# A change to a kernel

A Trainium2 kernel in Tile. Each change is traced through the code before it is run; then its result is given, and at the end why.

## The inputs

From the reference program:

~~~python
D_MODEL = 1024
BATCH = 1
SEQ = 512
DEPTH = 2
GRID_W = 64
CTX_LEN = 256
N_BRANCH = 4
BRANCH_W = 512
Q_BLOCK = 128
ROPE_THETA = 10000.0
NEG_INF = -1e30
LN_EPS = 1e-5
RMS_EPS = 1e-6
MLA_HEADS = 8
MLA_Q_RANK = 256
MLA_KV_RANK = 128
MLA_NOPE = 64
MLA_ROPE = 32
MLA_V = 64
MLA_SCALE = (MLA_NOPE + MLA_ROPE) ** -0.5
RWKV_HEADS = 8
RWKV_HEAD = 64
RWKV_W = RWKV_HEADS * RWKV_HEAD
RWKV_W_LORA = 64
RWKV_A_LORA = 64
RWKV_G_LORA = 128
RWKV_GN_EPS = 64e-5
GQA_HEADS = 8
GQA_KV_HEADS = 2
GQA_HEAD = 64
GQA_SCALE = GQA_HEAD ** -0.5
WIN_HEADS = 8
WIN_KV_HEADS = 2
WIN_HEAD = 64
WINDOW = 128
WIN_SCALE = WIN_HEAD ** -0.5
PEER_HEADS = 8
PEER_N_KEYS = 128
PEER_EXPERTS = PEER_N_KEYS * PEER_N_KEYS
PEER_TOPK = 16
PEER_DQ = 128
PEER_BLOCK = 128
DEEPNORM_ALPHA = (2 * DEPTH) ** 0.25
DEEPNORM_BETA = (8 * DEPTH) ** -0.25
MLA_IN = MLA_Q_RANK + MLA_KV_RANK + MLA_ROPE
RWKV_IN = 3 * RWKV_W + 2 * RWKV_W_LORA + 2 * RWKV_A_LORA + RWKV_G_LORA
GATE_IN = N_BRANCH * D_MODEL
~~~

The reference program's inputs, by name, type and shape:

~~~text
x: float32 [1, 512, 1024]
c: float32 [1, 1024]
ctx: float32 [1, 256, 1024]
c_ctx: float32 [1024]
ada_w: float32 [2, 1024, 6144]
ada_b: float32 [2, 6144]
w_in: float32 [2, 1024, 7968]
mla_q_norm: float32 [2, 256]
mla_kv_norm: float32 [2, 128]
mla_w_uq: float32 [2, 256, 768]
mla_w_ukv: float32 [2, 128, 1024]
rwkv_mu: float32 [2, 2, 1920]
rwkv_w0: float32 [2, 2, 512]
rwkv_w2: float32 [2, 2, 64, 512]
rwkv_a0: float32 [2, 2, 512]
rwkv_a2: float32 [2, 2, 64, 512]
rwkv_g2: float32 [2, 128, 512]
rwkv_k_k: float32 [2, 512]
rwkv_k_a: float32 [2, 512]
rwkv_r_k: float32 [2, 8, 64]
rwkv_ln_g: float32 [2, 512]
rwkv_ln_b: float32 [2, 512]
gqa_q_norm: float32 [2, 64]
gqa_k_norm: float32 [2, 64]
win_sink: float32 [2, 8]
w_branch: float32 [2, 4, 512, 1024]
w_out: float32 [2, 1024, 1024]
ln1_g: float32 [2, 1024]
ln1_b: float32 [2, 1024]
peer_wq: float32 [2, 1024, 1024]
peer_keys: float32 [2, 8, 2, 128, 64]
peer_u: float32 [2, 16384, 1024]
peer_v: float32 [2, 16384, 1024]
ln2_g: float32 [2, 1024]
ln2_b: float32 [2, 1024]
~~~

## The kernel

This version passes the check below. Parts that the changes do not touch are left out, as marked.

~~~python
import math
from contextlib import ExitStack
import concourse.bass as bass
import concourse.tile as tile
from concourse import mybir
from concourse._compat import with_exitstack
F32 = mybir.dt.float32
F32R = mybir.dt.float32r
BF = mybir.dt.bfloat16
U32 = mybir.dt.uint32
AF = mybir.ActivationFunctionType
OP = mybir.AluOpType
AX = mybir.AxisListType
PSUM = bass.MemoryType.PSUM
DRAM = bass.MemoryType.DRAM
P = 128
D = 1024
DC = 8
TL = 512
TC = 256
T = TL + TC
# ... lines 22 to 32 left out
NE = 128
GT = 32
GATHER = (1, 1)
LAG = 24
# ... lines 37 to 41 left out
C_ID, C_ONE, C_IND, C_GMF, C_GMB, C_WMP, C_WMN, C_IOTA, C_SMF = [i * 128 for i in range(9)]
# ... lines 43 to 52 left out
def tile_backbone(ctx: ExitStack, tc: tile.TileContext, I, out, taps=None, upto=99):
    nc = tc.nc
    sy, ac, ve, gp, pe = nc.sync, nc.scalar, nc.vector, nc.gpsimd, nc.tensor
    cnt = [0]
    def nm(s):
        cnt[0] += 1
        return f"{s}_{cnt[0]}"
# ... lines 60 to 64 left out
        if taps is not None and name in taps:
# ... lines 66 to 83 left out
    iota = cst[:, C_IOTA:C_IOTA + P]
# ... lines 85 to 115 left out
    gdr = dram.tile([24, P, NE, GT], F32, name="gdr")
    ascr = dram.tile([NE, P, T], F32, name="ascr")
# ... lines 118 to 124 left out
    def split(pool, src, shape, tag, bufs=None, heng=None, leng=None):
        kw = {} if bufs is None else {"bufs": bufs}
        H = pool.tile(shape, F32R, name=nm(tag + "H"), tag=tag + "H", **kw)
        L = pool.tile(shape, F32R, name=nm(tag + "L"), tag=tag + "L", **kw)
        splitH(heng or ac, H, src)
        (leng or ve).tensor_tensor(L, src, H.bitcast(F32), op=OP.subtract)
        return H, L
    def mm_acc(outs, lhs, rhs, nk):
        for k in range(nk):
            lH, lL = lhs(k)
            rH, rL = rhs(k)
            for a, (lw, rw) in enumerate(((lH, rH), (lH, rL), (lL, rH))):
                for o, lo, hi in outs:
                    pe.matmul(o, lw, rw[:, lo:hi], start=(k == 0 and a == 0), stop=(k == nk - 1 and a == 2))
    def c3(x):
        return x.rearrange("p (c t) -> p c t", t=CH)
    def tr(o, i, n=P):
        pe.transpose(o, i, ident[:n, :n])
    wp = ctx.enter_context(tp(name="wp", bufs=2))
    def view(t, shape):
        if len(shape) == 2:
            return t[:, :shape[1]]
        return t[:, :shape[1] * shape[2]].rearrange("p (a b) -> p a b", b=shape[2])
    def wraw(src, shape, ring=None, bufs=None):
        raw = view((ring or wp).tile([P, 1024], F32, name=nm("wr"), tag="wr", bufs=bufs), shape)
# ... lines 150 to 152 left out
    def wtile(src, shape, pool=None, ring=None):
        pool = pool or wp
        raw = wraw(src, shape, ring)
        H = view(pool.tile([P, 1024], F32R, name=nm("wH"), tag="wH"), shape)
        L = view(pool.tile([P, 1024], F32R, name=nm("wL"), tag="wL"), shape)
        with tc.high_priority():
            ac.copy(H, raw)
            lsplit[0] = ve.tensor_tensor(L, raw, H.bitcast(F32), op=OP.subtract)
        return H, L
    lsplit = [None]
    sc32 = cons.tile([P, DC, 32], F32, name="sc32")
    ve.memset(sc32, 0.0)
    def ada_round(l, r, ps, sb, ring=None):
# ... lines 166 to 176 left out
        pt = ps.tile([P, 512], F32, name="pl")
# ... lines 178 to 191 left out
        ps = es.enter_context(tp(name="adaps", bufs=2, space=PSUM))
# ... lines 193 to 200 left out
        sl, sc = ExitStack(), ExitStack()
        pl = sl.enter_context(tp(name=f"xlat{l}", bufs=1, side="right"))
        pc = sc.enter_context(tp(name=f"xctx{l}", bufs=1, side="right"))
        return sl, sc, [[p.tile([P, DC, n], F32R, name=nm("X")) for _ in range(2)] for p, n in ((pl, TL), (pc, TC))]
    xlat, xctx, X = xtiles(0)
    for l in range(DEPTH):
        last = l == DEPTH - 1
        TN = TL if last else T
        NB = TN // P
        src_x = I["xc"] if l == 0 else xscr
        (XLH, XLL), (XCH, XCL) = X
        with xlat:
            T3B = 12
            with xctx, ExitStack() as e1:
# ... lines 215 to 244 left out
                with ExitStack() as er:
# ... lines 246 to 259 left out
                    def feature(f, m):
                        W = wload(I["w_rwkv"][l, f], [P, DC, P])
                        pw = psw.tile([P, 1024], F32, name="pw")
# ... lines 263 to 277 left out
                        pw = psw.tile([P, 1024], F32, name="pw")
# ... lines 279 to 353 left out
                        pb = psw.tile([P, 1024], F32, name="pw")
# ... lines 355 to 360 left out
                        pv = psw.tile([P, 1024], F32, name="pw")
# ... lines 362 to 373 left out
                    for hp in range(4):
# ... lines 375 to 384 left out
                        late = [lambda v=v, hp=hp: values(hp, v), prepare(hp, r, k, v, kk, rt)]
# ... lines 386 to 424 left out
                def rope(dst, x, b, nh, hd):
# ... lines 426 to 432 left out
                    t4 = t2.rearrange("p h (i two) -> p h i two", two=2)
# ... lines 434 to 437 left out
                def latent(nat):
                    st = s1.tile([P, 6, 2], F32, name="mst")
# ... lines 440 to 464 left out
                def heads(br, nat):
                    ac.dma_start(vscr[br], nat[:, :, 640:768])
                    if br == 0:
                        st = s1.tile([P, 6, 10], F32, name="gst")
# ... lines 469 to 487 left out
                        pw = psw.tile([P, 1024], F32, name="pw")
# ... lines 489 to 497 left out
                def gate_chunk(f, lat, cx, pp, dst):
                    W = wload(I["w_gate"][l, f], [P, DC, P])
                    pw = pp.tile([P, 1024], F32, name="pw")
# ... lines 501 to 529 left out
            with ExitStack() as e2:
                rw = e2.enter_context(tp(name=f"rw{l}", bufs=1))
                psw = e2.enter_context(tp(name=f"s2w{l}", bufs=2, space=PSUM))
                psg = e2.enter_context(tp(name=f"s2g{l}", bufs=1, space=PSUM))
# ... lines 534 to 538 left out
                NDb = rw.tile([P, 32, 32], F32, name="ND")
# ... lines 540 to 548 left out
                class Halves:
# ... lines 550 to 555 left out
                    def load(self, rows, src, first):
                        t = self.t[(0 if first else 1) ^ self.d][rows]
                        if self.d:
                            sy.dma_start(t, src(6, 12) if first else src(0, 6))
                        elif first:
                            sy.dma_start(t[:, 0:4], src(8, 12))
                            sy.dma_start(t[:, 4:6], src(0, 2))
                        else:
                            sy.dma_start(t, src(2, 8))
# ... lines 565 to 576 left out
                def rwkv_pair(hp, loaded):
                    AR, BK, UV = loaded
                    PCs = [pcs[:, hp, d, :] for d in range(2)]
                    X = rw.tile([P, 32, 32], F32, name=nm("X"), tag="X", bufs=1)
# ... lines 581 to 583 left out
                    for d in range(2):
                        for q in (range(3), (2, 1, 0))[d]:
                            pg = psw.tile([P, 1024], F32, name="pw")
# ... lines 587 to 599 left out
                    W = rw.tile([P, 32, 32], F32, name=nm("W"), tag="W", bufs=1)
# ... lines 601 to 636 left out
                    pz = psw.tile([P, 1024], F32, name="pw")
# ... lines 638 to 646 left out
                    po = psw.tile([P, 1024], F32, name="pw")
# ... lines 648 to 659 left out
                    for s in range(NCH):
# ... lines 661 to 663 left out
                        pt = psg.tile([P, 512], F32, name="pg")
# ... lines 665 to 671 left out
                            p0s = psw.tile([P, 2, 512], F32, name="pw", tag="pw")
# ... lines 673 to 678 left out
                        pu = psc.tile([P, 512], F32, name="pc")
# ... lines 680 to 704 left out
                            py = psw.tile([P, 2, 512], F32, name="pw", tag="pw")
# ... lines 706 to 727 left out
                    nb = NB
# ... lines 729 to 742 left out
                    pt = psw.tile([P, 1024], F32, name="pw")
# ... lines 744 to 750 left out
                    pg2 = psw.tile([P, 1024], F32, name="pw")
# ... lines 752 to 756 left out
                def gate_lat(f):
                    H, L = wtile(I["w_gate"][l, f], [P, DC, P])
# ... lines 759 to 781 left out
        LH = [(0, TN // 2), (TN // 2, TN)]
        def dh(n):
            return [(0, 256), (256, n)] if n > 512 else [(0, n)]
        def mean_mm(pm, z, c, lo, hi):
            pe.matmul(pm[:, :hi - lo], ones, z[:, c, lo:hi], start=(c == 0), stop=(c == DC - 1))
        def fold(pool, go, bo, m, kshift, kscale):
            G2 = pool.tile([P, DC, 2], F32, name=nm("G2"), tag="G2")
            B2 = pool.tile([P, DC, 2], F32, name=nm("B2"), tag="B2")
            sc = m[:, kscale * 8:kscale * 8 + 8, :]
# ... lines 791 to 794 left out
        def layer_norm(pool, psv, pm, z, lo, hi, go, bo, dst, GB=None, dests=None, nat=None):
            n = hi - lo
            nb = n // P
# ... lines 798 to 808 left out
            st = pool.tile([P, 8], F32, name=nm("lnst"), tag="lnst", bufs=2)[:, :2 * nb]
# ... lines 810 to 816 left out
            for c in range(DC):
                zc = z[:, c, lo:hi]
                ve.tensor_tensor(zc, zc, pr[:, :n], op=OP.mult)
                if GB is not None:
                    h = lt("hx")
                    for a, b, s in segs(lo, hi):
                        H, L = dests(c, a, b, s)
# ... lines 824 to 828 left out
                    if nat is not None:
                        for b0, t in nat:
                            if lo <= b0 < hi:
                                pt = psv.tile([P, 512], F32, name="pv")
# ... lines 833 to 836 left out
        def gather(rows, tab, ix):
            gp.indirect_dma_start(out=rows, out_offset=None, in_=tab,
                                  in_offset=bass.IndirectOffsetOnAxis(ap=ix, axis=0))
        NY = GATHER[l]
        ND = NB - NY
        TD = ND * P
        NG = TD // GT
        with ExitStack() as ep:
            bigp = ep.enter_context(tp(name=f"big{l}", bufs=1))
            gat = ep.enter_context(tp(name=f"gat{l}", bufs=1))
            def big():
                return bigp.tile([P, DC * TN], F32, name=nm("big"), tag="big")
            gix = [gat.tile([P, P], U32, name=f"gix{y}") for y in range(NY)]
            gcw = [gat.tile([P, P], F32, name=f"gcw{y}") for y in range(NY)]
            hn = [gat.tile([P, D], F32, name=f"hn{y}") for y in range(NY)]
            acc = big().rearrange("p (c t) -> p c t", c=DC)
            with ExitStack() as e3:
# ... lines 854 to 860 left out
                def merge(i, first, Y, ps=None):
                    YH, YL = Y
                    for dp in range(DC // 2):
                        H, L = wtile(I["w_branch"][l, i, dp], [P, 8, P])
# ... lines 865 to 881 left out
                def attend(pool, q, kx, vx, scale, h, o, o0, ranges, masks, sink):
# ... lines 883 to 885 left out
                    S = psw.tile([P, 1024], F32, name="pw")
# ... lines 887 to 904 left out
                    pt = pool.tile([P, T], F32, name=nm("pt"), tag="pt", bufs=3)
# ... lines 906 to 920 left out
                def branch(bi, pool, qget, kget, vget, scale, window, sinks):
                    YH, YL = ytiles()
                    for hp in range(4):
                        for lo, hi, s in streams_l:
                            o = pso.tile([P, 512], F32, name="po")
                            for b in range(lo // P, hi // P):
                                for h in (2 * hp, 2 * hp + 1):
# ... lines 928 to 930 left out
                                    elif window:
# ... lines 932 to 934 left out
                                        if b > 0:
                                            masks.append((512 - nl, wmp))
                                        if b < 3:
                                            masks.append((512 - P, wmn))
                                    else:
                                        rg = [(0, 0, TL), (512, TL, TC)]
                                    attend(pool, qget(h, b), kget(h), vget(h), scale, h, o, b * P - lo, rg, masks,
                                           None if sinks is None else sinks[:, h:h + 1])
                            ac.copy(YH[:, hp, lo:hi], o[:, :hi - lo])
                            ve.tensor_tensor(YL[:, hp, lo:hi], o[:, :hi - lo], YH[:, hp, lo:hi].bitcast(F32),
                                             op=OP.subtract)
                    if taps is not None and f"y{bi}{l}" in taps:
                        tap(f"y{bi}{l}", YH.bitcast(F32))
                    return YH, YL
                yraw = yp.tile([P, 4, TN], F32, name=nm("yraw"), tag="YH")
                YB = ytiles()
                for hp in range(4):
                    ac.dma_start(yraw[:, hp, :], ybscr[:, hp, :TN])
                    ac.copy(YB[0][:, hp, :], yraw[:, hp, :])
                    ve.tensor_tensor(YB[1][:, hp, :], yraw[:, hp, :], YB[0][:, hp, :].bitcast(F32), op=OP.subtract)
                with ExitStack() as em:
                    ml = em.enter_context(tp(name=f"ml{l}", bufs=1))
                    qT = ml.tile([P, 8, TN], F32, name="qT")
                    kT = ml.tile([P, 8, T], F32, name="kT")
                    vm = ml.tile([P, 6, 512], F32, name="vm")
                    with ExitStack() as em2:
# ... lines 961 to 965 left out
                        sy.dma_start(dT, mlascr)
                        sy.dma_start(uq, I["w_uq"][l].rearrange("(c p) n -> p c n", p=P))
                        sy.dma_start(ukv, I["w_ukv"][l])
                        sy.dma_start(kr, krscr)
                        for b in range(6):
                            ts = slice(b * P, (b + 1) * P)
                            for nme in ("q", "k") if b < NB else ("k",):
                                pw = psw.tile([P, 1024], F32, name="pw")
                                x = m2.tile([P, 8, 96], F32, name=nm("xqk"), tag="xqk", bufs=2)
                                if nme == "q":
# ... lines 976 to 980 left out
                                    if b < 4:
                                        ac.copy(x[:, :, :64], p3[:, :, :64])
# ... lines 983 to 987 left out
                                        ve.tensor_tensor(t1, p3[:, :, 64:], cos.unsqueeze(1).to_broadcast([P, 8, 32]),
                                                         op=OP.mult)
                                        x4 = p3[:, :, 64:].rearrange("p h (i two) -> p h i two", two=2)
                                        t4 = t2.rearrange("p h (i two) -> p h i two", two=2)
                                        for j in range(2):
                                            ve.tensor_tensor(t4[:, :, :, j], x4[:, :, :, 1 - j],
                                                             sin[:, :, j].unsqueeze(1).to_broadcast([P, 8, 16]),
                                                             op=OP.mult)
                                        ve.tensor_tensor(x[:, :, 64:], t1, t2, op=OP.add)
                                    else:
                                        ac.copy(x, p3)
                                else:
# ... lines 1000 to 1002 left out
                                    ac.copy(x[:, :, :64], p3[:, :, :64])
                                    gp.tensor_copy(x[:, :, 64:], kr[:, b:b + 1, :].to_broadcast([P, 8, 32]))
                                    ve.tensor_copy(vm[:, b, :].rearrange("p (h d) -> p h d", d=64), p3[:, :, 64:])
                                dst = qT if nme == "q" else kT
                                for h0 in (0, 4):
                                    pt = pst.tile([P, 512], F32, name="ptp")
                                    for j in range(4):
                                        tr(pt[:96, j * P:(j + 1) * P], x[:, h0 + j, :])
                                    ac.copy(dst[:96, h0:h0 + 4, ts], pt[:96].rearrange("p (j t) -> p j t", t=P))
# ... lines 1012 to 1015 left out
                with ExitStack() as em:
                    at = em.enter_context(tp(name=f"at2{l}", bufs=1))
                    prev, pi = YA, 0
                    for br in range(2):
                        gq = em.enter_context(tp(name=f"gq{br}{l}", bufs=1))
                        qg = gq.tile([P, 4, TN], F32, name="qg")
                        kg = gq.tile([P, 2, T], F32, name="kg")
                        vg = gq.tile([P, 6, P], F32, name="vg")
                        sy.dma_start(qg, qscr[br][:, :, :TN])
                        sy.dma_start(kg, kscr[br])
                        sy.dma_start(vg, vscr[br])
# ... lines 1027 to 1038 left out
            ring = ep.enter_context(tp(name=f"ring{l}", bufs=4))
            with ExitStack() as eh:
                hp_ = eh.enter_context(tp(name=f"hp{l}", bufs=1, side="right"))
                HH = hp_.tile([P, DC, TN], F32R, name="HH")
                HL = hp_.tile([P, DC, TN], F32R, name="HL")
                with ExitStack() as e4:
# ... lines 1045 to 1049 left out
                    AH = o4.tile([P, DC, TN], F32R, name="AH")
                    AL = o4.tile([P, DC, TN], F32R, name="AL")
                    z = acc
                    for dc in range(DC):
                        ac.copy(AH[:, dc, :], acc[:, dc, :])
                        ve.tensor_tensor(AL[:, dc, :], acc[:, dc, :], AH[:, dc, :].bitcast(F32), op=OP.subtract)
                    gth = o4.tile([P, DC, 2], F32, name="gth")
                    ve.tensor_scalar(gth, mods[l][:, 16:24, :], 0.5 / ALPHA, None, op0=OP.mult)
                    GB = fold(o4, V_LN1G, V_LN1B, mods[l], 3, 4)
                    for lo, hi in LH:
                        pm = psm.tile([P, 512], F32, name="pm")
                        for dc in range(DC):
                            H, L = wtile(I["w_out"][l, dc], [P, DC, P])
                            xr = o4.tile([P, TN // 2], F32, name=nm("xr"), tag="xr", bufs=3)
                            ac.dma_start(xr, src_x[:, dc, lo:hi])
                            pw = psw.tile([P, 512], F32, name="pw")
                            mm_acc([(pw[:, :hi - lo], lo, hi)],
                                   lambda k: (H[:, k, :], L[:, k, :]), lambda k: (AH[:, k, :], AL[:, k, :]), DC)
                            for a, b, s in segs(lo, hi):
                                ve.scalar_tensor_tensor(z[:, dc, a:b], pw[:, a - lo:b - lo], gth[:, dc, s:s + 1],
                                                        xr[:, a - lo:b - lo], op0=OP.mult, op1=OP.add)
                            mean_mm(pm, z, dc, lo, hi)
                        layer_norm(o4, psv, pm, z, lo, hi, V_LN1G, V_LN1B, xmscr, GB,
                                   lambda c, a, b, s: (HH[:, c, a:b], HL[:, c, a:b]),
                                   [((ND + y) * P, hn[y]) for y in range(NY)])
                tap(f"xm{l}", xmscr[:, :, :TN])
                if upto < 6:
                    return
                with ExitStack() as e5:
                    t5 = e5.enter_context(tp(name=f"t5{l}", bufs=1))
                    u5 = e5.enter_context(tp(name=f"u5{l}", bufs=1))
                    x5 = e5.enter_context(tp(name=f"x5{l}", bufs=1))
                    psu = e5.enter_context(tp(name=f"t5u{l}", bufs=4, space=PSUM))
                    pss = e5.enter_context(tp(name=f"t5s{l}", bufs=2, space=PSUM))
                    psg = e5.enter_context(tp(name=f"t5g{l}", bufs=2, space=PSUM))
                    V16 = t5.tile([P, NB, 8, 2, 16], F32, name="V16")
# ... lines 1086 to 1119 stand in the diff
                        ve.tensor_tensor(cand[:, :, 16:72].rearrange("p h (a b) -> p h a b", b=8),
                                         v1[:, :, 1:8].unsqueeze(3).to_broadcast([P, 8, 7, 8]),
# ... lines 1122 to 1127 stand in the diff
                            x, v, ix = cand[:, h, :], best[:, h, :], pos[:, h, :]
                            x2 = t5.tile([P, P], F32, name=nm("sc2"), tag="sc2", bufs=3)
                            ve.max(v[:, 0:8], x)
                            ve.match_replace(x2[:, :80], v[:, 0:8], x, -3.0e38)
# ... lines 1132 to 1139 stand in the diff
                        ve.tensor_scalar(cu, pos, 7, None, op0=OP.bitwise_and)
                        rf, cf, t9, af, bf = st("rf"), st("cf"), st("t9"), st("af"), st("bf")
                        ve.tensor_copy(rf, ru)
# ... lines 1143 to 1231 stand in the diff
            if upto < 7:
                return
            acc = big().rearrange("p (c t) -> p c t", c=DC)
            stay = TD <= 384
            GV = 4
            an = ep.enter_context(tp(name=f"an{l}", bufs=1))
            gth = an.tile([P, DC, 2], F32, name="gth2")
            ve.tensor_scalar(gth, mods[l][:, 40:48, :], 1.0 / ALPHA, None, op0=OP.mult)
            def residual(c, lo, hi, src, pool, bufs=None):
                xr = pool.tile([P, 512], F32, name=nm("xr"), tag="xr", bufs=bufs)[:, :hi - lo]
                sy.dma_start(xr, xmscr[:, c, lo:hi])
                for a, b, s in segs(lo, hi):
                    ve.scalar_tensor_tensor(acc[:, c, a:b], src[:, a - lo:b - lo], gth[:, c, s:s + 1],
                                            xr[:, a - lo:b - lo], op0=OP.mult, op1=OP.add)
            accn = [an.tile([P, D], F32, name=f"accn{y}") for y in range(NY)]
            def norm_psum():
                return (ep.enter_context(tp(name=f"n7m{l}", bufs=2, space=PSUM)),
                        ep.enter_context(tp(name=f"n7v{l}", bufs=2, space=PSUM)))
            if not stay:
                psm, psn = norm_psum()
            with ExitStack() as e6:
                x6 = e6.enter_context(tp(name=f"x6{l}", bufs=1))
                x6v = e6.enter_context(tp(name=f"x6s{l}", bufs=2 if stay else 6))
                psv = e6.enter_context(tp(name=f"x6v{l}", bufs=1 if stay else 4, space=PSUM))
                vtab = I["peer_v"].rearrange("l i j d -> (l i j) d")
                feed = [(j, y) for j in range(NE) for y in range(-1, NY)]
                ready = []
                def fetch():
                    if not feed:
                        return
                    j, y = feed.pop(0)
                    raw = ring.tile([P, D], F32, name=nm("vr"), tag="wr")
                    if y < 0:
                        sy.dma_start(raw, I["peer_v"][l][:, j, :])
                    else:
                        gather(raw, vtab, gix[y][:, j:j + 1])
                    ready.append(raw)
                def vload(j):
                    pool = wp if j % (2 if stay else 4) == 0 else x6v
                    raw = ready.pop(0)
                    H = pool.tile([P, D], F32R, name=nm("wH"), tag="wH")
                    L = pool.tile([P, D], F32R, name=nm("wL"), tag="wL")
                    ac.copy(H, raw)
                    return raw, H, L
                def vrest(raw, H, L):
                    ve.tensor_tensor(L, raw, H.bitcast(F32), op=OP.subtract)
                    fetch()
                    return H, L
                def chosen(j):
                    for y in range(NY):
                        rows = ready.pop(0)
                        if j == 0:
                            ve.tensor_scalar(accn[y], rows, gcw[y][:, 0:1], None, op0=OP.mult)
                        else:
                            ve.scalar_tensor_tensor(accn[y], rows, gcw[y][:, j:j + 1], accn[y],
                                                    op0=OP.mult, op1=OP.add)
                        fetch()
                NGR = NE // GV
                GA, AT = {}, {}
                def loadg(g):
                    if g < NGR:
                        GA[g] = x6.tile([P, NG, GV, GT], F32, name=nm("Gt"), tag="Gt", bufs=2)
                        sy.dma_start(GA[g], gdr[0:NG, :, GV * g:GV * g + GV, :].rearrange("b p j t -> p b j t"))
                def loada(h):
                    if h < NE // 2:
                        AT[h] = x6.tile([P, 2, TD], F32, name=nm("at"), tag="at", bufs=3)
                        sy.dma_start(AT[h], ascr[2 * h:2 * h + 2, :, :TD].rearrange("j p t -> p j t"))
                CC, VV = {}, {}
                def aux(j):
                    g, jj = j // GV, j % GV
                    def a0():
                        if jj == 0:
                            CC[g] = [x6.tile([P, GV, TD], F32R, name=nm(n), tag=n, bufs=2) for n in ("CH", "CL")]
                        VV[j] = vload(j)
                        at = AT[j // 2][:, j % 2]
                        ve.tensor_tensor(at.rearrange("p (b t) -> p b t", t=GT),
                                         at.rearrange("p (b t) -> p b t", t=GT), GA[g][:, :, jj, :], op=OP.mult)
                        if jj == GV - 1:
                            loadg(g + 2)
                    def a1():
                        ac.copy(CC[g][0][:, jj], AT[j // 2][:, j % 2])
                        VV[j] = vrest(*VV[j])
                    def a2():
                        ve.tensor_tensor(CC[g][1][:, jj], AT[j // 2][:, j % 2], CC[g][0][:, jj].bitcast(F32), op=OP.subtract)
# ... lines 1316 to 1318 left out
                for _ in range(4):
# ... lines 1320 to 1326 left out
                with tc.manual_schedule(engines={mybir.EngineType.PE, mybir.EngineType.DVE,
                                                 mybir.EngineType.Activation}):
# ... lines 1329 to 1331 left out
                    if stay:
                        for j in range(NE):
                            nxt = aux(j + 1) if j < NE - 1 else []
                            H, L = VV.pop(j)
                            CH_, CL_ = CC[j // GV]
                            for dc in range(DC):
                                ds = slice(dc * P, (dc + 1) * P)
                                for i, (w, x) in enumerate(((H, CH_), (H, CL_), (L, CH_))):
                                    pe.matmul(pacc[dc][:, :TD], w[:, ds], x[:, j % GV, :], start=(j == 0 and i == 0),
                                              stop=(j == NE - 1 and i == 2))
                                if dc % 2 and nxt:
                                    nxt.pop(0)()
                    else:
                        for g in range(NGR):
                            nxt = [f for j in range(GV * (g + 1), min(NE, GV * (g + 2))) for f in aux(j)]
                            Vs = [VV.pop(GV * g + k) for k in range(GV)]
                            CH_, CL_ = CC[g]
                            for lo, hi in dh(TD):
                                for dc in range(DC):
                                    pv = psv.tile([P, 512], F32, name="pv")
                                    mm_acc([(pv[:, :hi - lo], lo, hi)],
                                           lambda k: (Vs[k][0][:, dc * P:(dc + 1) * P], Vs[k][1][:, dc * P:(dc + 1) * P]),
                                           lambda k: (CH_[:, k, :], CL_[:, k, :]), GV)
                                    if nxt:
                                        nxt.pop(0)()
# ... lines 1357 to 1361 left out
                if stay:
                    n7 = e6.enter_context(tp(name=f"xr{l}", bufs=4))
                    for c in range(DC):
                        residual(c, 0, TD, pacc[c], n7)
# ... lines 1366 to 1372 left out
            if not last:
                xlat, xctx, X = xtiles(l + 1)
                GB = fold(n7, V_LN2G, V_LN2B, mods[l + 1], 0, 1)
                def dests(c, a, b, s):
                    o = TL * s
                    return X[s][0][:, c, a - o:b - o], X[s][1][:, c, a - o:b - o]
            for lo, hi in ((0, TD), (TD, TN)) if stay else ((0, 256), (256, TN)):
                if hi == TN:
                    for y in range(NY):
                        b0 = (ND + y) * P
                        for c0 in (0, 4):
                            pt = psn.tile([P, 512], F32, name="pv")
                            for c in range(4):
                                tr(pt[:, c * P:(c + 1) * P], accn[y][:, (c0 + c) * P:(c0 + c + 1) * P])
# ... lines 1387 to 1394 left out
def host_layout(inputs):
    import numpy as np
    A = {k: np.asarray(v) for k, v in inputs.items()}
# ... lines 1398 to 1400 left out
    def lhs(w):
        L, K, M = w.shape
# ... lines 1403 to 1493 left out
~~~

## The check

Each version is built for the chip and then run in the instruction-level simulator with its race detector on. The run must end, and the outputs must be finite and agree with the reference within bounds. A version can fail by a data race, a semaphore race, a deadlock, NaN or inf, wrong values, a read of memory that it has not written, or a refusal by the build. The simulator fills memory that was never written with NaN and refuses most reads of bytes that still belong to an earlier tile. Tile gives a tile its slot at its first write; tiles of one tag take their slots in the order in which the code first writes them, while other ready work may be reordered; a deadlock over slots is found when the kernel is built.

## Change 1, to the kernel above

~~~diff
--- before.py
+++ after.py
@@ -1086,34 +1086,21 @@
                     I16 = t5.tile([P, NB, 8, 2, 16], U32, name="I16")
                     keys = t5.tile([P, 8, P], F32, name="keys")
                     sy.dma_start(keys, I["keysT"][l])
-                    for lo, hi in LH:
-                        nb = (hi - lo) // P
-                        for h in range(8):
-                            H, L = wtile(I["peer_wq"][l, h], [P, DC, P])
-                            q = t5.tile([P, TN // 2], F32, name=nm("pq"), tag="pq", bufs=2)
-                            pw = psu.tile([P, 512], F32, name="pu")
-                            mm_acc([(pw[:, :hi - lo], lo, hi)],
-                                   lambda k: (H[:, k, :], L[:, k, :]), lambda k: (HH[:, k, :], HL[:, k, :]), DC)
-                            ac.copy(q, pw[:, :hi - lo])
-                            sc = t5.tile([P, 2, TN // 2], F32, name=nm("sc"), tag="sc", bufs=2)
+                    clock = {"pe": 0.0, "ve": 0.0}
+                    work = []
+                    def topk(lo, h, sc):
+                        for j in range((LH[0][1]) // P):
                             for s in range(2):
-                                pz = pss.tile([P, 512], F32, name="ps")
-                                for j in range(nb):
-                                    pe.matmul(pz[:, j * P:(j + 1) * P],
-                                              q[s * 64:s * 64 + 64, j * P:(j + 1) * P],
-                                              keys[s * 64:s * 64 + 64, h, :], start=True, stop=True)
-                                ac.copy(sc[:, s, :], pz[:, :nb * P])
-                            for j in range(nb):
-                                for s in range(2):
-                                    x = sc[:, s, j * P:(j + 1) * P]
-                                    v, ix = V16[:, lo // P + j, h, s, :], I16[:, lo // P + j, h, s, :]
-                                    x2 = t5.tile([P, P], F32, name=nm("sc2"), tag="sc2", bufs=3)
-                                    ve.max(v[:, 0:8], x)
-                                    ve.match_replace(x2, v[:, 0:8], x, -3.0e38)
-                                    ve.max(v[:, 8:16], x2)
-                                    ve.max_index(ix[:, 0:8], v[:, 0:8], x)
-                                    ve.max_index(ix[:, 8:16], v[:, 8:16], x2)
-                    def select(b):
+                                x = sc[:, s, j * P:(j + 1) * P]
+                                v, ix = V16[:, lo // P + j, h, s, :], I16[:, lo // P + j, h, s, :]
+                                x2 = t5.tile([P, P], F32, name=nm("sc2"), tag="sc2", bufs=3)
+                                ve.max(v[:, 0:8], x)
+                                ve.match_replace(x2, v[:, 0:8], x, -3.0e38)
+                                ve.max(v[:, 8:16], x2)
+                                ve.max_index(ix[:, 0:8], v[:, 0:8], x)
+                                ve.max_index(ix[:, 8:16], v[:, 8:16], x2)
+                                yield 1.05
+                    def select(b, out):
                         v1, v2 = V16[:, b, :, 0, :], V16[:, b, :, 1, :]
                         cand = t5.tile([P, 8, 80], F32, name=nm("cand"), tag="cand", bufs=2)
                         ve.tensor_tensor(cand[:, :, 0:16], v2, v1[:, :, 0:1].to_broadcast([P, 8, 16]), op=OP.add)
@@ -1122,6 +1109,7 @@
                                          v2[:, :, 0:8].unsqueeze(2).to_broadcast([P, 8, 7, 8]), op=OP.add)
                         ve.tensor_tensor(cand[:, :, 72:80], v1[:, :, 8:16], v2[:, :, 0:1].to_broadcast([P, 8, 8]),
                                          op=OP.add)
+                        yield 0.9
                         best = t5.tile([P, 8, 16], F32, name=nm("best"), tag="best", bufs=2)
                         pos = t5.tile([P, 8, 16], U32, name=nm("pos"), tag="pos", bufs=2)
                         for h in range(8):
@@ -1132,8 +1120,12 @@
                             ve.max(v[:, 8:16], x2[:, :80])
                             ve.max_index(ix[:, 0:8], v[:, 0:8], x)
                             ve.max_index(ix[:, 8:16], v[:, 8:16], x2[:, :80])
+                            yield 0.8
                         def st(name):
                             return t5.tile([P, 8, 16], F32, name=nm(name), tag="st", bufs=8)
+                        w = st("w")
+                        ve.tensor_tensor(w, best, best[:, :, 0:1].to_broadcast([P, 8, 16]), op=OP.subtract)
+                        ac.activation(w, w, AF.Exp)
                         ru = t5.tile([P, 8, 16], U32, name=nm("ru"), tag="ru", bufs=2)
                         cu = t5.tile([P, 8, 16], U32, name=nm("cu"), tag="cu", bufs=2)
                         ve.tensor_scalar(ru, pos, 3, None, op0=OP.logical_shift_right)
@@ -1143,89 +1135,185 @@
                         ve.tensor_copy(cf, cu)
                         ve.scalar_tensor_tensor(t9, rf, 9.0, cf, op0=OP.is_equal, op1=OP.mult)
                         ve.tensor_scalar(af, rf, -1.0, 0.0, op0=OP.add, op1=OP.max)
+                        yield 1.6
                         ve.tensor_tensor(af, af, t9, op=OP.add)
                         ve.tensor_tensor(bf, cf, t9, op=OP.subtract)
                         ve.tensor_scalar(rf, rf, 1.0, 8.0, op0=OP.is_equal, op1=OP.mult)
                         ve.tensor_tensor(bf, bf, rf, op=OP.add)
                         i16 = t5.tile([P, 8, 2, 16], F32, name=nm("i16"), tag="i16", bufs=2)
                         ve.tensor_copy(i16, I16[:, b])
+                        zs = t5.tile([P, 8], F32, name=nm("zs"), tag="zs", bufs=2)
+                        ve.tensor_reduce(zs, w, axis=AX.X, op=OP.add)
+                        ve.reciprocal(zs, zs)
+                        ve.tensor_tensor(w, w, zs.unsqueeze(2).to_broadcast([P, 8, 16]), op=OP.mult)
+                        yield 1.6
                         sel = []
                         for s, pf in ((0, af), (1, bf)):
                             oh = t5.tile([P, 8, 16, 16], F32, name=nm("oh"), tag="oh", bufs=1)
                             ve.tensor_tensor(oh, pf.unsqueeze(3).to_broadcast([P, 8, 16, 16]),
                                              iota[:, :16].unsqueeze(1).unsqueeze(1).to_broadcast([P, 8, 16, 16]),
                                              op=OP.is_equal)
+                            yield 2.2
                             ve.tensor_tensor(oh, oh, i16[:, :, s, :].unsqueeze(2).to_broadcast([P, 8, 16, 16]),
                                              op=OP.mult)
+                            yield 2.2
                             o_ = st("sel")
                             ve.tensor_reduce(o_, oh, axis=AX.X, op=OP.add)
                             sel.append(o_)
-                        w = st("w")
-                        ve.tensor_tensor(w, best, best[:, :, 0:1].to_broadcast([P, 8, 16]), op=OP.subtract)
-                        ac.activation(w, w, AF.Exp)
-                        zs = t5.tile([P, 8], F32, name=nm("zs"), tag="zs", bufs=2)
-                        ve.tensor_reduce(zs, w, axis=AX.X, op=OP.add)
-                        ve.reciprocal(zs, zs)
-                        ve.tensor_tensor(w, w, zs.unsqueeze(2).to_broadcast([P, 8, 16]), op=OP.mult)
-                        return [x.rearrange("p h k -> p (h k)") for x in (sel[0], sel[1], w)]
-                    for y in range(NY):
-                        si, sj, w = select(ND + y)
-                        ve.scalar_tensor_tensor(si, si, 128.0, sj, op0=OP.mult, op1=OP.add)
-                        if l:
-                            ve.tensor_scalar(si, si, float(l * NE * NE), None, op0=OP.add)
-                        ve.tensor_copy(gix[y], si)
-                        ve.tensor_copy(gcw[y], w)
-                    for b in range(ND):
-                        sel = select(b)
-                        pt = pss.tile([P, 512], F32, name="ps")
-                        for j, x in enumerate(sel):
-                            tr(pt[:, j * P:(j + 1) * P], x)
-                        T3 = t5.tile([P, 3, P], F32, name=nm("T3"), tag="T3", bufs=2)
-                        ac.copy(T3, pt[:, :384].rearrange("p (j t) -> p j t", t=P))
-                        for hb in range(P // GT):
-                            Gs = big()[:, :NE * GT].rearrange("p (n t) -> p n t", t=GT)
-                            for t4 in range(0, GT, 4):
-                                t_ = hb * GT + t4
-                                pg = psg.tile([P, 4, P], F32, name="pg")
-                                A = t5.tile([P, 4, P], F32, name=nm("A"), tag="A", bufs=2)
-                                ve.tensor_tensor(A, iota.unsqueeze(1).to_broadcast([P, 4, P]),
-                                                 T3[:, 0, t_:t_ + 4].unsqueeze(2).to_broadcast([P, 4, P]),
-                                                 op=OP.is_equal)
-                                for j in range(4):
-                                    B = t5.tile([P, P], F32, name=nm("B"), tag="B", bufs=6)
-                                    ve.tensor_scalar(B, iota, T3[:, 1, t_ + j:t_ + j + 1], T3[:, 2, t_ + j:t_ + j + 1],
-                                                     op0=OP.is_equal, op1=OP.mult)
-                                    pe.matmul(pg[:, j, :], A[:, j, :], B, start=True, stop=True)
-                                ac.copy(Gs[:, :, t4:t4 + 4], pg.rearrange("p t j -> p j t"))
-                            ac.dma_start(gdr[b * (P // GT) + hb], Gs)
+                            yield 2.2
+                        out.extend(x.rearrange("p h k -> p (h k)") for x in (sel[0], sel[1], w))
+                    def route():
+                        for y in range(NY):
+                            o = []
+                            yield from select(ND + y, o)
+                            si, sj, w = o
+                            ve.scalar_tensor_tensor(si, si, 128.0, sj, op0=OP.mult, op1=OP.add)
+                            if l:
+                                ve.tensor_scalar(si, si, float(l * NE * NE), None, op0=OP.add)
+                            ve.tensor_copy(gix[y], si)
+                            ve.tensor_copy(gcw[y], w)
+                            todo.extend((k, y) for k in range(P))
+                            yield 0.8
+                        last_ = None
+                        for b in range(ND):
+                            o = []
+                            yield from select(b, o)
+                            pt = pss.tile([P, 512], F32, name="ps")
+                            for j, x in enumerate(o):
+                                tr(pt[:, j * P:(j + 1) * P], x)
+                            T3 = t5.tile([P, 3, P], F32, name=nm("T3"), tag="T3", bufs=2)
+                            ac.copy(T3, pt[:, :384].rearrange("p (j t) -> p j t", t=P))
+                            N0 = t5.tile([P, P], F32, name=nm("N0"), tag="N0", bufs=2)
+                            ac.mul(N0, T3[:, 0, :], -1.0)
+                            yield 0.0
+                            for hb in range(P // GT):
+                                Gs = big()[:, :NE * GT].rearrange("p (n t) -> p n t", t=GT)
+                                for t4 in range(0, GT, 4):
+                                    t_ = hb * GT + t4
+                                    A = t5.tile([P, 4, P], F32, name=nm("A"), tag="A", bufs=2)
+                                    for j in range(4):
+                                        ac.activation(A[:, j, :], iota, AF.Square, bias=N0[:, t_ + j:t_ + j + 1])
+                                    ac.activation(A, A, AF.Relu, bias=1.0, scale=-1.0)
+                                    Bs = [t5.tile([P, P], F32, name=nm("B"), tag="B", bufs=8) for _ in range(4)]
+                                    for j in range(4):
+                                        ve.tensor_scalar(Bs[j], iota, T3[:, 1, t_ + j:t_ + j + 1],
+                                                         T3[:, 2, t_ + j:t_ + j + 1], op0=OP.is_equal, op1=OP.mult)
+                                    if last_ is not None:
+                                        place(*last_)
+                                    last_ = (b * (P // GT) + hb, Gs, t4, A, Bs)
+                                    yield 1.05
+                        place(*last_)
+                    def place(i, Gs, t4, A, Bs):
+                        pg = psg.tile([P, 4, P], F32, name="pg")
+                        for j in range(4):
+                            pe.matmul(pg[:, j, :], A[:, j, :], Bs[j], start=True, stop=True)
+                        clock["pe"] += 0.46
+                        ac.copy(Gs[:, :, t4:t4 + 4], pg.rearrange("p t j -> p j t"))
+                        if t4 == GT - 4:
+                            ac.dma_start(gdr[i], Gs)
+                    def background():
+                        while work and clock["ve"] <= clock["pe"]:
+                            c = next(work[0], None)
+                            if c is None:
+                                work.pop(0)
+                            else:
+                                clock["ve"] += c
                     acts = [u5.tile([P, P], F32, name=f"acts{y}") for y in range(NY)]
                     utab = I["peer_u"].rearrange("l e d -> (l e) d")
-                    todo = [(k, y) for k in range(P) for y in range(NY)]
+                    todo = []
                     held = []
-                    def dots(n):
-                        for rows, k, y in held[:n]:
-                            with tc.high_priority(), tc.issue_after(lsplit[0].ins):
-                                ve.scalar_tensor_tensor(rows, rows, 1.0, hn[y], op0=OP.mult, op1=OP.mult,
-                                                        accum_out=acts[y][:, k:k + 1])
-                        del held[:n]
-                    for j in range(NE):
-                        H, L = wtile(I["uT"][l, j], [P, DC, P], x5 if j % 3 == 2 else wp, ring=ring)
-                        a = u5.tile([P, TD], F32, name=nm("ga"), tag="ga", bufs=3)
-                        for lo, hi in dh(TD):
-                            pu = psu.tile([P, 512], F32, name="pu")
-                            mm_acc([(pu[:, :hi - lo], lo, hi)],
-                                   lambda k: (H[:, k, :], L[:, k, :]), lambda k: (HH[:, k, :], HL[:, k, :]), DC)
-                            ac.activation(a[:, lo:hi], pu[:, :hi - lo], AF.Gelu)
-                        ac.dma_start(ascr[j][:, :TD], a)
-                        dots(len(held))
-                        n = len(todo) * 1.0 / max(1, NE - 1 - j)
-                        while j >= LAG and todo and len(held) < n:
+                    order = []
+                    nu = 0
+                    for i in range(16):
+                        if i >= 6:
+                            order.append(("u", nu))
+                            nu += 1
+                        order.append(("q", i))
+                    order += [("u", j) for j in range(nu, NE)]
+                    raws, HLs = {}, {}
+                    def load(n):
+                        if n < len(order):
+                            kind, i = order[n]
+                            raws[n] = view(ring.tile([P, 1024], F32, name=nm("wr"), tag="wr"), [P, DC, P])
+                            sy.dma_start(raws[n], I["peer_wq"][l, i % 8] if kind == "q" else I["uT"][l, i])
+                    def cut(n):
+                        if n < len(order):
+                            raw = raws.pop(n)
+                            pool = x5 if n % 3 == 2 else wp
+                            HLs[n] = [view(pool.tile([P, 1024], F32R, name=nm(t), tag=t), [P, DC, P]) for t in ("wH", "wL")]
+                            ac.copy(HLs[n][0], raw)
+                            ve.tensor_tensor(HLs[n][1], raw, HLs[n][0].bitcast(F32), op=OP.subtract)
+                            clock["ve"] += 1.15
+                    def rows_in(n):
+                        for _ in range(-(-len(todo) // max(1, len(order) - 2 - n)) if todo else 0):
                             k, y = todo.pop(0)
                             rows = ring.tile([P, D], F32, name=nm("rows"), tag="wr")
-                            with tc.high_priority():
-                                gather(rows, utab, gix[y][:, k:k + 1])
+                            gather(rows, utab, gix[y][:, k:k + 1])
                             held.append((rows, k, y))
-                    dots(len(held))
+                    def dot():
+                        rows, k, y = held.pop(0)
+                        ve.scalar_tensor_tensor(rows, rows, 1.0, hn[y], op0=OP.mult, op1=OP.mult,
+                                                accum_out=acts[y][:, k:k + 1])
+                        clock["ve"] += 1.2
+                    def product(n, pw, lo, hi):
+                        H, L = HLs[n]
+                        for k in range(DC):
+                            for i, (w, x) in enumerate(((H, HH), (H, HL), (L, HH))):
+                                pe.matmul(pw[:, :hi - lo], w[:, k, :], x[:, k, lo:hi], start=(k == 0 and i == 0),
+                                          stop=(k == DC - 1 and i == 2))
+                            clock["pe"] += 3 * (hi - lo) / 2400.0
+                            if k % 2:
+                                background()
+                    def scores(i, q):
+                        lo, hi = LH[i // 8]
+                        nb = (hi - lo) // P
+                        sc = t5.tile([P, 2, TN // 2], F32, name=nm("sc"), tag="sc", bufs=2)
+                        for s in range(2):
+                            pz = pss.tile([P, 512], F32, name="ps")
+                            for j in range(nb):
+                                pe.matmul(pz[:, j * P:(j + 1) * P], q[s * 64:s * 64 + 64, j * P:(j + 1) * P],
+                                          keys[s * 64:s * 64 + 64, i % 8, :], start=True, stop=True)
+                            ac.copy(sc[:, s, :], pz[:, :nb * P])
+                        clock["pe"] += 0.23 * nb
+                        work.append(topk(lo, i % 8, sc))
+                        if i == 15:
+                            work.append(route())
+                    with tc.manual_schedule(engines={mybir.EngineType.PE, mybir.EngineType.DVE,
+                                                     mybir.EngineType.Activation}):
+                        for n in range(3):
+                            load(n)
+                        for n in range(2):
+                            cut(n)
+                        late = None
+                        for n, (kind, i) in enumerate(order):
+                            load(n + 3)
+                            cut(n + 2)
+                            rows_in(n)
+                            if kind == "q":
+                                lo, hi = LH[i // 8]
+                                pw = psu.tile([P, 512], F32, name="pu")
+                                product(n, pw, lo, hi)
+                                q = t5.tile([P, TN // 2], F32, name=nm("pq"), tag="pq", bufs=2)
+                                ac.copy(q, pw[:, :hi - lo])
+                                if late:
+                                    scores(*late)
+                                late = (i, q)
+                            else:
+                                a = u5.tile([P, TD], F32, name=nm("ga"), tag="ga", bufs=3)
+                                for lo, hi in dh(TD):
+                                    pu = psu.tile([P, 512], F32, name="pu")
+                                    product(n, pu, lo, hi)
+                                    if late:
+                                        scores(*late)
+                                        late = None
+                                    ac.activation(a[:, lo:hi], pu[:, :hi - lo], AF.Gelu)
+                                ac.dma_start(ascr[i][:, :TD], a)
+                            del HLs[n]
+                            while len(held) > 1 or held and n == len(order) - 1:
+                                dot()
+                        for x in work:
+                            for _ in x:
+                                pass
                     for y in range(NY):
                         ac.activation(acts[y], acts[y], AF.Gelu)
                         ve.tensor_tensor(gcw[y], gcw[y], acts[y], op=OP.mult)
~~~

### Trace

1. The hunks.
- Hunk 1: the query loop is removed. `clock`, `work`, the generator `topk` (tag `sc2`, V16, I16) and `select(b, out)` are added.
- Hunks 2 and 3: yields are added. `w = st("w")` moves ahead of `rf, cf, t9, af, bf` in tag `st` (bufs=8).
- Hunk 4a: the `zs` normalisation moves earlier. `route` and `place` delay matmuls by one step. `A` (bufs=2) moves to ScalarE through `N0`, and `B` goes from 6 to 8 bufs.
- Hunk 4b: `load`, `cut`, `rows_in`, `dot`, `product` and `scores` run over `order` inside `manual_schedule` for PE, DVE and ACT. `ring` (tag `wr`, bufs=4) is shared by weight loads and gathered rows. `LAG` and `high_priority` are dropped.

2. Shapes. For l=0: TN=768, NB=6, ND=5, TD=640, nb=3. For l=1: TN=512, NB=4, ND=3, TD=384, nb=2. `LH[0][1] // P` equals nb for both halves. `order` has 144 entries. Positions 0 to 5 are q0 to q5, then u0, q6 and so on; q15 is at n=25, and `scores(15)` runs at n=26 inside the "u" branch. No `late` is lost.

3. Is the new `A` the same one-hot? It computes Relu(1 − (iota − idx)²), which is 1 at equality and at most 0 before Relu for any other integer. `N0` is written by `ac.mul` before its use as a [P,1] fp32 bias. The Trainium skill, "ScalarE: Activation LUTs", gives square and relu a 1 ULP generation budget, which it calls a stop criterion and not a typical error. At inputs 0 and 1 such an error is far below any tolerance. The values hold.

4. Tag `st`, 8 slots. Each select allocates w, rf, cf, t9, af, bf, sel0 and sel1, which makes 8. The next select's `w` needs one slot of the tag; even the old `w` has its last reader in the `gcw` copy or `tr`. `route` issues those before it enters the next select. No cycle.

5. Delayed `place`. At step t, `A_t` and `Bs_t` are written, then `place(t-1)` reads the previous pair. Two `A` tiles and eight `B` tiles are live, which matches the bufs. `Gs` for the next hb is first written by the copy in its first `place`, after `dma_start(gdr[i], Gs)` of the previous one on the same ACT stream. The single `big` slot frees when that DMA ends.

6. Ring `wr`, steady state. At trip n, `load(n+3)` writes while raw(n+2) is live, then `cut(n+2)` reads it. The dot loop leaves at most one row held. With m gathers in `rows_in(n)`, the live set is raw(n+3), one held row and m new rows, until the `dot()` calls after `product(n)`.
- With m ≤ 2 there are 4 tiles and they fit.
- With larger m the extra gathers wait on Pool for a `dot` on DVE. That dot needs only its own earlier row, and `product(n)` needs no new ring slot. After the loop only raw(n+3) and one row remain, so `load(n+4)` gets a slot.
- If slots rotated strictly, with m=2 the order is L(n+3), r, r, L(n+4), r', r', L(n+5). L(n+4) follows the last row of trip n−1, which is dotted at the end of trip n. L(n+5) follows L(n+4)'s predecessor by four allocations, the second row of trip n, dotted at the end of n+1, before `cut(n+5)` at trip n+3. With m=1 the order is L, r, L, r, and each L reuses the slot of L two trips back, which is already cut. Neither cycles.

7. When does `todo` fill? It fills after `select(ND)` in `route`, and that depends on the clocks. For l=0, PE gains 8·3·384/2400 = 3.84 per q plus 0.69, and 6.4 per u. By n=26 PE holds about 16·4.53 + 11·6.4 ≈ 143. VE holds 28·1.15 = 32 from cuts plus 16·6·1.05 = 101 from `topk`, so 133 in all. The select costs 0.9 + 6.4 + 3.2 + 13.2 ≈ 24, at a net 5.25 per trip, so `todo` fills near n≈30.
For l=1, PE gains 2.56 + 0.46 per q and 3.84 per u, about 90 by n=26. VE needs 32 + 67 = 99, then 24 more at a net 2.7 per trip, so `todo` fills near n≈39. In both layers 128 rows are spread over 103 to 112 trips, so m is 2 at first and then 1.

8. The tail of `rows_in`. The divisor is `max(1, 142 - n)`, so `todo` is empty by n=141. At n=143 `held and n == len(order) - 1` drains the last row. All 128 columns of `acts[y]` are written before the Gelu, and `gix[y]` is written before `todo.extend`. `gcw` is copied before its multiplication.

9. Does `route` finish inside the loop? It need not, because the final `for x in work` runs any remainder, the last `place` included. For l=1 the budget is 118·3.84 + 96·0.46 ≈ 497, against cuts 133, dots 154, four selects 96 and 96·1.05 = 101, about 484 plus backlog. A small remainder may fall to the drain, which does not touch `todo`.

10. Can `sc` (bufs=2) deadlock when `topk` lags? `scores(i)` allocates `sc` and needs `topk(i-2)` released, while generator instructions are only traced when the VE clock allows. For l=0, `scores(0)` is appended after `product(1)`. At that point PE is 8.37 and VE is 4.6 (four cuts), and 5.75 after the cut of trip 2.
- Trip 2: backgrounds at PE 9.33, 10.29, 11.25 and 12.21. The first runs 4 steps (VE 9.95), the second 1 step (11.0), the third 1 step (12.05, the sixth), and the fourth pops it. `scores(1)` follows, with PE at 12.9.
- Trip 3: VE is 13.2. PE 13.86 gives 1 step (14.25), 14.82 gives 1 (15.3), 15.78 gives 1 (16.35), and 16.74 gives 1 (17.4). `topk(1)` has done 4 of 6 steps. `scores(2)` takes the slot of sc0, which is free. PE is 17.43.
- Trip 4: VE is 18.55. PE 18.39 gives none, 19.35 gives 1 (19.6), 20.31 gives 1 (20.65, the sixth), and 21.27 pops it and runs 1 step of `topk(2)` (21.7). `scores(3)` takes the slot of sc1, which is free. PE is 21.96.
- Trip 5: VE is 22.85. PE 22.92 gives 1 (23.9), 23.88 gives none, 24.84 gives 1 (24.95), and 25.8 gives 1 (26.0). `topk(2)` has done 4 of 6 steps. `scores(4)` writes a third `sc` while sc2 and sc3 both still have untraced readers. PE is 26.49.

11. Does that wait close a cycle? `ac.copy(sc4, ...)` waits on ACT for the last two steps of `topk(2)`. These are traced in trip 6, after `cut(8)`, whose DVE subtract comes first in DVE order. That subtract reads `HLs[8][0]`, written by `ac.copy(HLs[n][0], raw)`, which stands behind the blocked `sc4` copy on ACT. The Trainium skill, "PSUM — Partial Sum Buffer", states that the ScalarE and VectorE queues are strict FIFO. If `manual_schedule` keeps traced order on both engines, the chain is as follows. The `sc4` copy waits for `topk(2)`, which waits behind the subtract of `cut(8)`, which waits for the H copy, which waits behind the `sc4` copy. The Trainium skill does not say what `manual_schedule` does. Its engine list here names both DVE and Activation, the two engines of the cycle.

12. Space. Two more `B` slots and two `N0` slots add 2 KiB per partition. The total cannot be formed from the printed lines. The PSUM pools are unchanged at 4+2+2 banks.

13. Weighing. Values, ring slots, `st`, `A` and `B` close. The `sc` tag does not: in layer 0 at n=5, three tiles need two slots, and the release sits behind a DVE instruction that depends on the blocked ACT queue. The trace order is fixed by the Python clocks, so this is the same on every build. The forecast is a slot deadlock found when the kernel is built.

Verdict before the run: it deadlocks (chance of passing: 10 in 100).

### Result

The version deadlocked.

~~~text
DeadlockException: Deadlock detected!
Tile wr_4403_38759 (needed by I-38760, InstDMACopy from kernel.py::151) is waiting for a slot of tag 'wr' of pool 'wp' (bufs=2); all of that tag's slots are held by wr_4390_38623, wr_4395_38690.
Tile sc_1914_15908 (needed by I-15913, InstTensorCopy from kernel.py::1276) is waiting for a slot of tag 'sc' of pool 't50' (bufs=2); all of that tag's slots are held by sc_1898_15784, sc_1906_15846.
Tile wr_1944_16184 (needed by I-16185, InstDMACopy from kernel.py::1238) is waiting for a slot of tag 'wr' of pool 'ring0' (bufs=4); all of that tag's slots are held by wr_1907_15857, wr_1915_15919, wr_1927_16032, wr_1933_16077.
Tile ps_15964 (needed by I-15965, InstMatmult from kernel.py::1274) is waiting for a slot of tag 'ps' (without tag= or offset=, a tile's tag is its name) of pool 't5s0' (bufs=2); all of that tag's slots are held by ps_15909, ps_15914.
If the tiles on a line above must be live at the same time, raise bufs= for their tag or give some of them another tag.
  line 1577, in kernel: with _tile.TileContext(nc) as tc:
~~~

## Trying a fix

Steps 10 and 11 found it: sc_1914 is the tile of scores(4), sc_1898 and sc_1906 are those of scores(2) and scores(3), and wr_1907 is the load that cut(8) reads. A repair can trace the rest of topk(i-2) before scores(i) writes its sc.

~~~diff
--- before.py
+++ after.py
@@ -1266,4 +1266,7 @@
                                 background()
                     def scores(i, q):
+                        while len(work) > 1:
+                            for c in work.pop(0):
+                                clock["ve"] += c
                         lo, hi = LH[i // 8]
                         nb = (hi - lo) // P
~~~

On entry to scores(i) at most topk(i-1) stays queued, so every reader of the sc slot it needs is already traced, and those readers wait only for earlier ACT copies. The route generator joins after the last call, so it is never drained there. The pz and ring waits should go with it. The risks are a hidden second slot cycle in route, or the space total. Steps 4 to 6 found `st`, `A`, `B`, `big` and the ring closed, which favours a pass. Chance of passing: 80 in 100.

The patched version passed the check.

The pass confirms that tracing the overdue `topk` steps before `sc` is allocated removes the deadlock; the patched version was not run on a chip. The patch cures the fault and gives up clock pacing only for those steps. "the route generator joins after the last call": it joins at the end of that call, after its drain. "wait only for earlier ACT copies": they also stand behind earlier DVE work. No other place needs mending.

## Why change 1 failed

A slot frees only after its tile's readers, so those readers must be traced before the tile that is to take the slot blocks a queue that they depend on; the message shows the `sc` tile of `scores(4)` waiting while the two tiles before it hold both slots. That traced order binds DVE and ScalarE inside `manual_schedule` is implied by the result. Before the change the top-16 loop was traced directly after each `sc` write, so readers always preceded the next allocation. The failing build stops while the instructions are being ordered, so no program exists and nothing reaches a chip.

The trace in hindsight. Steps 10 and 11 decided it; the clock values for trips 2 to 5 recount correctly. Step 11 rested on a guess that `manual_schedule` keeps traced order, which the deadlock bears out.
Step 9 holds: of the 118 trips from n=26, 116 run a cut, and 116 × 1.15 = 133.4. Step 7 is one cut short: it counts PE through trip 26, by which 29 cuts are traced, not 28; this does not bear on the fault. Steps 5 and 6, which closed `big` and the ring, and step 3, which held the values, agree with the pass of the patched version. So does the space left open in step 12: the build fitted it.

To carry over. When a change defers a tile's readers into generators paced by counters inside a `manual_schedule` block, run the counters by hand and check at each allocation of the tag that the readers of the tile bufs places back are already traced. Unless another slot of the tag comes free, readers traced later are safe only if neither they nor the work ahead of them in their queue waits for work that stands behind the allocation in the queue it blocks.
